# A change to a kernel

A Trainium2 kernel in raw Bass. Each change is traced through the code before it is run; then its result is given, and at the end why.

## The inputs

From the reference program:

~~~python
D_MODEL = 1024
BATCH = 1
SEQ = 256
DEPTH = 2
HEAD_DIM = 64
NSA_HEADS = 8
NSA_KV_HEADS = 2
NSA_GROUP = NSA_HEADS // NSA_KV_HEADS
MOBA_HEADS = 8
MIX_WIDTH = (NSA_HEADS + MOBA_HEADS) * HEAD_DIM
ROT_DIM = HEAD_DIM // 4
ROPE_THETA = 500000.0
CMP_LEN = 32
CMP_STRIDE = 16
CMP_HIDDEN = 256
SLC_BLOCK = 64
SLC_TOPN = 16
WINDOW = 512
MOBA_BLOCK = 256
MOBA_TOPK = 3
Q_BLOCK = 128
SLC_CHUNK = 128
MOBA_CHUNK = 32
D_FF = 2816
EPS = 1e-6
NEG = -1e30
FORCE_BONUS = 1e4
NSA_Q_COLS = NSA_HEADS * HEAD_DIM
NSA_KV_COLS = 3 * 2 * NSA_KV_HEADS * HEAD_DIM
NSA_GATE_COLS = NSA_HEADS * 3
MOBA_COLS = 3 * MOBA_HEADS * HEAD_DIM
IN_COLS = NSA_Q_COLS + NSA_KV_COLS + NSA_GATE_COLS + MOBA_COLS
RW_HEADS = 8
RW_HEAD_DIM = 64
RW_WIDTH = RW_HEADS * RW_HEAD_DIM
RW_DECAY_RANK = 64
RW_ICLR_RANK = 64
RW_GATE_RANK = 128
RW_COLS = 3 * RW_WIDTH + RW_DECAY_RANK + RW_ICLR_RANK + RW_GATE_RANK
RW_GN_EPS = 64e-5
RET_HEADS = 4
RET_QK_DIM = 64
RET_V_DIM = 128
RET_CHUNK = 128
def setup_inputs(seed=0):
    out = dict(first_inputs(seed))
    for name, value in second_inputs(seed + 1).items():
        if name != "x":
            out[name + "_2"] = value
    return out
def setup_inputs(seed=0):
    import zlib
    import numpy as np
    out = dict(_drawn_inputs(seed))
    spreads = {}
    factors = {'norm_ffn1': 3.579,
     'norm_mix': 4.318,
     'pos_ck': 8.0,
     'norm_ffn2': 4.128,
     'rw_w_up_2': 8.0,
     'rw_a0_2': 6.018,
     'rw_k_k_2': 4.867,
     'rw_k_a_2': 4.236,
     'rw_lnx_g_2': 5.402,
     'rw_lnx_b_2': 8.0,
     'sg_ln_g_2': 6.443,
     'sg_ln_b_2': 23.897,
     'ffn_conv_b_2': 4.942,
     'sg_b_2': 3.03}
    for name, (base, spread) in spreads.items():
        noise = np.random.default_rng([zlib.crc32(name.encode()), seed]).standard_normal(out[name].shape)
        drawn = base * np.exp(spread * noise) if base else spread * noise
        out[name] = __import__('jax').numpy.asarray(drawn.astype(out[name].dtype))
    for name, factor in factors.items():
        out[name] = (out[name] * factor).astype(out[name].dtype)
    return out
~~~

## The kernel

This version passes the check below. Parts that the changes do not touch are left out, as marked.

~~~python
from collections import Counter
from contextlib import ExitStack
import concourse.bass as bass
import numpy as np
from concourse import mybir
F32 = mybir.dt.float32
ALU = mybir.AluOpType
ACT = mybir.ActivationFunctionType
AX = mybir.AxisListType.X
P = 128
D = 1024
KT = D // P
S = 256
# ... lines 14 to 18 left out
DH = 64
NH = 8
# ... lines 21 to 23 left out
Q_COLS = NH * DH
KV_COLS = 6 * GROUPS * DH
GATE_COLS = NH * 3
IN_COLS = Q_COLS + KV_COLS + GATE_COLS + 3 * Q_COLS
MOBA_OFF = Q_COLS + KV_COLS + GATE_COLS
ROT = DH // 4
CMP_LEN, CMP_STRIDE, CMP_HID = 32, 16, 256
N_CMP = (S - CMP_LEN) // CMP_STRIDE + 1
CJ = CMP_LEN * DH // P
# ... lines 33 to 59 left out
    at, place = 0, {}
# ... lines 61 to 78 left out
def norm_scalar(act, c, ph, t, before=None):
    s, n0 = ph.s, ph.n0
    for half in range(2):
        n, cols = 2 * t + half, slice(half * D // 2, (half + 1) * D // 2)
# ... lines 83 to 101 left out
        cols = slice(half * D // 2, (half + 1) * D // 2)
# ... lines 103 to 129 left out
def turned_low_vector(dve, c, banks, ph, high, low):
    for b in range(2 * NT):
        dve.wait_ge(ph.s["hT_high"], ph.n0["hT_high"] + b + 1)
        bank, out = turned_block(c, banks, low, b)
        dve.tensor_tensor(out, bank, plain(turned_block(c, banks, high, b)[1]), ALU.subtract).then_inc(ph.s["hT_ready"], 1)
NORM_COUNTS = dict(sumsq_ready=4, sum_ready=2, root_ready=2, rstd_ready=2, h_ready=4, turned=4, hT_high=4, hT_ready=4)
# ... lines 136 to 151 left out
class FfnMemory:
    def __init__(self, at, name, place):
        part = KT * FF_W
        def block(kind, col):
            return at(f"{name}_{kind}_{col}", col, [P, part], F32R if "split" in kind else F32)[:]
        self.hT = at(f"{name}_hT_split", place["hT"], [P, 2, KT, S], F32R)
        self.act = at(f"{name}_act_split", place["act"], [P, 2, 2, 2, S], F32R)
        self.arrived = [[block(f"arrived_gate_up{slot}", col) for col in cols] for slot, cols in enumerate(place["arrived"])]
        self.arrived_down = block("arrived_down", place["arrived_down"])
        self.parts = [[[block(f"split_gate_up{slot}", col) for col in cols] for cols in place["parts"][slot]] for slot in range(2)]
        self.down_parts = [[block("split_down", col) for col in cols] for cols in place["down_parts"]]
        if "taps" in place:
            self.taps = at(f"{name}_taps", place["taps"], [P, 2, CONV_W])
def blocks(first, *shape):
    width = KT * FF_W
    if not shape:
        return first
    step = width * int(np.prod(shape[1:]))
    return [blocks(first + n * step, *shape[1:]) for n in range(shape[0])]
def ffn_phase(nc, c, phase, mem, gain, weights, factor=0.5, conv=None, turn_banks=FIRST_BANKS, same_as=None):
# ... lines 172 to 176 left out
    hT_parts, act_parts = mem.hT, mem.act
# ... lines 178 to 180 left out
    w = [[split(mem.parts if part < 2 else mem.down_parts, part, slot) for slot in range(2)] for part in range(3)]
    hT = (hT_parts[:, 0], hT_parts[:, 1])
    act_high, act_low = act_parts[:, 0], act_parts[:, 1]
    acts = c.work[:, 0:4 * S].rearrange("p (s f n) -> p s f n", s=2, f=2)
    if conv is not None:
        conv_buf = c.h[:].rearrange("p t (a b n) -> p t a b n", a=2, b=2)
        taps = mem.taps
# ... lines 188 to 193 left out
    def tap(slot, which, f, j):
        at = (which * 2 + f) * 4 + j
        return taps[:, slot, at:at + 1]
    def arrived(part, slot):
        return mem.arrived_down if part == 2 else mem.arrived[slot][part]
    def flat(a):
        return a.rearrange("p k n -> p (k n)")
    def sync(sp):
        def load_gu(i, slot, reuse):
            if reuse:
                sp.wait_ge(s["gu_split"], n0["gu_split"] + i * 2 - 2)
            for part in range(2):
                sp.dma_start(arrived(part, slot), weights[bass.ds(i * (3 * P) + part * P, P), :]
                             ).then_inc(s[gu_loaded[part][slot]], 16)
        def load_down(i, slot, reuse):
            if reuse:
                sp.wait_ge(s["down_split"], n0["down_split"] + i)
            sp.dma_start(arrived(2, slot), weights[bass.ds(i * (3 * P) + 2 * P, P), :]).then_inc(s["down"], 16)
        def load_taps(i, slot, reuse):
            if conv is not None:
                if reuse:
                    sp.wait_ge(s["act_ready"], n0["act_ready"] + i * 2 - 2)
                sp.dma_start(taps[:, slot], conv[bass.ds(i * P, P), :]).then_inc(taps_loaded[slot], 16)
# ... lines 217 to 241 left out
    def scalar(act):
        def high_part(i, slot, n_loads, reuse, part):
# ... lines 244 to 246 left out
            act.activation(flat(w[part][slot][0]), arrived(part, slot), ACT.Copy).then_inc(s["gu_high"], 1)
# ... lines 248 to 250 left out
        def high_down(i, slot, reuse):
# ... lines 252 to 254 left out
            act.activation(flat(w[2][slot][0]), arrived(2, slot), ACT.Copy).then_inc(s["down_high"], 1)
# ... lines 256 to 289 left out
        turned_high_scalar(act, c, turn_banks, ph, hT[0])
# ... lines 291 to 309 left out
    def low_part(dve, i, slot, part):
        dve.wait_ge(s["gu_high"], n0["gu_high"] + (i * 2 + part + (1 if ph.prev else 0)))
        high, low = w[part][slot]
        dve.tensor_tensor(flat(low), arrived(part, slot), plain(flat(high)), ALU.subtract).then_inc(s["gu_split"], 1)
# ... lines 314 to 318 left out
    def vector(dve):
# ... lines 320 to 322 left out
        def low_down(i, slot):
            dve.wait_ge(s["down_high"], n0["down_high"] + i + 1)
            high, low = w[2][slot]
            dve.tensor_tensor(flat(low), arrived(2, slot), plain(flat(high)), ALU.subtract).then_inc(s["down_split"], 1)
# ... lines 327 to 357 left out
        def first_gate(f, low_done):
            cols = slice(f * P, (f + 1) * P)
            value = arrived(0, 0).rearrange("p (k n) -> p k n", k=KT)[:, :, cols]
            high, low = (part[:, :, cols] for part in w[0][0])
            dve.tensor_copy(high, value).then_inc(s["first_high"], 1)
            dve.wait_ge(s["first_high"], n0["first_high"] + f + 1)
            dve.tensor_tensor(low, value, plain(high), ALU.subtract).then_inc(low_done, 1)
        if ph.prev:
            turned_low_vector(dve, c, turn_banks, ph, hT[0], hT[1])
        else:
# ... lines 368 to 371 left out
            turned_low_vector(dve, c, turn_banks, ph, hT[0], hT[1])
# ... lines 373 to 399 left out
    def tensor(pe):
# ... lines 401 to 403 left out
        def hidden(i, slot, first=False):
            for f in range(2):
                bank = c.ps[2 * slot + f]
                for part in range(2):
# ... lines 408 to 413 left out
                    high, low = w[part][slot]
                    for k in range(KT):
                        if first and f == 0 and part == 0 and k in (0, KT // 2):
                            pe.wait_ge(s["hT_ready"], n0["hT_ready"] + (3 if k == 0 else 4))
                        last = matmul3(pe, bank[:, part * S:(part + 1) * S],
                                       (high[:, k, f * P:(f + 1) * P], low[:, k, f * P:(f + 1) * P]),
                                       (hT[0][:, k, :], hT[1][:, k, :]), k == 0, k == KT - 1)
# ... lines 421 to 438 left out
        with pe.Fori(0, LOOPS - 1) as i:
            hidden(i * 2 + LOOP0, 1)
            down(i * 2 + LOOP0 - 1, 0)
            hidden(i * 2 + LOOP0 + 1, 0)
            down(i * 2 + LOOP0, 1)
        hidden(LAST - 1, 1)
        down(LAST - 2, 0)
        hidden(LAST, 0)
        pe.wait_ge(s["down_split"], n0["down_split"] + LAST)
        pe.wait_ge(s["act_ready"], n0["act_ready"] + 2 * LAST)
        for t in range(NT if conv is not None else 1):
            for half in range(2):
                for f in range(2):
                    down_bank(1, f, t, half, False, False)
        pe.wait_ge(s["down_split"], n0["down_split"] + N_CHUNK)
        pe.wait_ge(s["act_ready"], n0["act_ready"] + 2 * N_CHUNK)
        for half in range(2):
            down_bank(0, 0, 0, half, False, False)
            down_bank(0, 1, 0, half, False, True).then_inc(s["bank_done"], 1)
        for half in range(2):
            for f in range(2 if conv is None else 0):
                down_bank(1, f, 1, half, False, False)
            down_bank(0, 0, 1, half, False, False)
            down_bank(0, 1, 1, half, False, True).then_inc(s["bank_done"], 1)
    def free_gain(sp):
        sp.wait_ge(s["h_ready"], n0["h_ready"] + 2 * NT)
    def free_first(sp):
        sp.wait_ge(s["gu_split"], n0["gu_split"] + 2 * N_CHUNK)
    def free_down(sp):
        sp.wait_ge(s["down_split"], n0["down_split"] + N_CHUNK)
    def free_parts(act):
        act.wait_ge(s["hidden_ready"], n0["hidden_ready"] + 2 * N_CHUNK)
    even, odd = 16 * (N_CHUNK - N_CHUNK // 2), 16 * (N_CHUNK // 2)
    ph.counts = Counter(gain_loaded=16, gate0=even, up0=even, gate1=odd, up1=odd, down=16 * N_CHUNK, gu_split=2 * N_CHUNK,
                        down_high=N_CHUNK, down_split=N_CHUNK, down_done=N_CHUNK - 2, bank_done=2 * NT, residual_done=2 * NT,
                        **{name: 2 * N_CHUNK for name in "hidden_ready silu_ready product_ready act_high act_ready".split()},
                        **NORM_COUNTS)
    def count_first():
        ph.counts.update(dict(gu_high=2 * N_CHUNK) if ph.prev else dict(gu_high=2 * N_CHUNK - 1, first_high=2, first_low=1))
    ph.count_first = count_first
    ph.free_gain, ph.free_first, ph.free_second, ph.free_down, ph.free_parts = free_gain, free_first, free_first, free_down, free_parts
    ph.sync, ph.scalar, ph.vector, ph.tensor = sync, scalar, vector, tensor
    ph.vector_split, ph.vector_norm = vector_split, vector_norm
    return ph
RING = 3
UNIT = KT * 2 * P
class Ring:
    def __init__(self, ph, used, use_counts, arrived, parts):
        self.arrived, self.parts = arrived, parts
        self.s, self.n0, self.used, self.use_counts = ph.s, ph.n0, used, use_counts
    def load(self, sp, n, src):
        if n >= RING:
            sp.wait_ge(self.s["unit_split"], self.n0["unit_split"] + n - RING + 1)
        width = src.shape[1]
        sp.dma_start(self.arrived[n % RING][:, 0:width], src).then_inc(self.s[f"unit{n % RING}"], 16)
    def high(self, eng, n, width=UNIT, part=None):
        eng.wait_ge(self.s[f"unit{n % RING}"], self.n0[f"unit{n % RING}"] + 16 * (n // RING + 1))
        if n >= RING:
            eng.wait_ge(self.s[self.used], self.n0[self.used] + self.use_counts[n - RING])
        cols = slice(0, width) if part is None else slice(part * width // 4, (part + 1) * width // 4)
        eng.activation(self.parts[n % RING][0][:, cols], self.arrived[n % RING][:, cols], ACT.Copy
                       ).then_inc(self.s["unit_high"], 4 if part is None else 1)
    def low(self, eng, n, width=UNIT, part=None):
        slot = n % RING
        cols = slice(0, width) if part is None else slice(part * width // 4, (part + 1) * width // 4)
        eng.wait_ge(self.s["unit_high"], self.n0["unit_high"] + 4 * n + (4 if part is None else part + 1))
        last = eng.tensor_tensor(self.parts[slot][1][:, cols], self.arrived[slot][:, cols],
                                 plain(self.parts[slot][0][:, cols]), ALU.subtract)
        if part in (None, 3):
            last.then_inc(self.s["unit_split"], 1)
    def operand(self, n, first, width):
        return tuple(self.parts[n % RING][lo][:, first:first + width] for lo in range(2))
RING_NAMES = " unit0 unit1 unit2 unit_high unit_split"
def both(parts, *index):
    return tuple(parts[(slice(None), lo, *index)] for lo in range(2))
FIRST_BASE = 45568
N_JOBS = 22
JOBS_FIRST = 12
N_WORK = 3 * NT * 4 * NH + 3 * NT * P + NT * NH
W_UNIT = KT * (2 * P + GATE_COLS)
# ... lines 519 to 532 stand in the diff
    c.gates = at("gates", 22560, [P, NT, GATE_COLS])
    c.kc = at("k_cmp", 22608, [P, GROUPS, 16])
    c.vc = at("v_cmp_by_head", 22640, [P, NH, DH])
    widths = (UNIT, UNIT, W_UNIT)
    c.units_arrived = [at(f"mixer_arrived{n}", col, [P, w]) for n, (col, w) in enumerate(zip((23152, 25200, 43632), widths))]
    c.units_parts = [[at(f"mixer_parts{n}_{lo}", col + lo * w, [P, w], F32R)[:] for lo in range(2)] for n, (col, w) in enumerate(zip((27248, 31344, 35440), widths))]
    c.cos_part = c.work[:, 0:2 * S].rearrange("p (a n) -> p a n", a=2)
    c.kcols = c.h[:].rearrange("p t d -> p (t d)")[:, 0:2 * GROUPS * CJ * N_CMP].rearrange(
        "p (v g j n) -> p v g j n", v=2, g=GROUPS, j=CJ)
    hid_w = 2 * 2 * GROUPS * 16
    c.hid = c.work[:, 2 * S:2 * S + hid_w].rearrange("p (v f g n) -> p v f g n", v=2, f=2, g=GROUPS)
    c.hid_v = c.work[:, 2 * S + hid_w:2 * S + hid_w + 2 * NH * 16].rearrange("p (f g r n) -> p f g r n", f=2, g=GROUPS, r=REP)
Q_T, KS_T, KW_T, MQ_T, MK_T = 0, 4, 5, 6, 10
N_ROT = 14
CMP_T = N_ROT
N_TURNED = N_ROT + 4
W_IN = 4 * P + 4 * P + 2 * P + 2 * P + GATE_COLS + 3 * Q_COLS
WI_UNITS = [(n * 2 * P, 2 * P) for n in range(5)] + [(10 * P, 2 * P + GATE_COLS)]
WI_UNITS += [(12 * P + GATE_COLS + n * 2 * P, 2 * P) for n in range(6)]
def w_in_columns():
    def head(first, n):
        return list(range(first + n * DH, first + (n + 1) * DH))
    def kv(which):
        return Q_COLS + which * GROUPS * DH
    order = []
    for which in (0, 1):
        for g in range(GROUPS):
            order += head(kv(which), g) * 2
    for j in range(REP):
        order += head(0, j) + head(0, REP + j)
    for which in (2, 4, 3, 5):
        order += head(kv(which), 0) + head(kv(which), 1)
    order += range(kv(6), IN_COLS)
    assert len(order) == W_IN
    return order
def attention_units():
    units = []
    for t in range(NT):
        units += [(t, b, h) for b in (1, 2) for h in range(NH)]
    return units + [(t, 3, h) for t in range(NT) for h in range(NH)]
NSA_COUNTS = dict(gain_loaded=16, unit0=96, unit1=80, unit2=80, pos_loaded=32, wc1_loaded=32, wc2_loaded=64,
                  pad_ready=1, unit_high=64, copied=22, gelu_ready=1, exp_ready=48, pT_ready=48, cmp_exp=1,
                  oT_high=4, unit_split=16, kcols_ready=1, sin_done=14, rotated=14, repeated=1, masked=48,
                  kv_copied=2, cmp_masked=1, cmp_max_ready=1, cmp_shifted=1, cmp_kept=1, cmp_sum_ready=1,
                  norm_step=24, cmp_pT_ready=1, branch_read=6, nsa_done=2, oT_ready=4, nsa_added=2, moba_done=2,
                  residual_done=4, projected=23, swapped=14, hid_ready=1, scored=48, kv_ready=1, p_turned=48,
                  cmp_scored=4, added=48, cmp_turned=1, cmp_summed=2, o_turned=4, nsa_out=2, out_ready=4, **NORM_COUNTS)
def nsa_phase(nc, c, gain, w_in, pos, w_c1, w_c2, w_out, same_as=None):
    ph = Phase(nc, "nsa",
                                "gain_loaded pos_loaded wc1_loaded wc2_loaded projected copied swapped sin_done rotated "
                                "kcols_ready pad_ready hid_ready gelu_ready repeated kv_ready kv_copied cmp_scored cmp_masked "
                                "cmp_max_ready cmp_shifted cmp_exp cmp_kept cmp_sum_ready cmp_turned cmp_pT_ready cmp_summed "
                                "scored masked exp_ready p_turned pT_ready added norm_step branch_read nsa_done moba_done o_turned "
                                "oT_high oT_ready nsa_out nsa_added out_ready residual_done" + NORM_NAMES + RING_NAMES, same_as)
    s, n0 = ph.s, ph.n0
    jobs = [(j // 2, j % 2 * P, "plain", CMP_T + j) for j in range(4)]
    jobs += [(2 + j // 2, j % 2 * P, "rotate", Q_T + j) for j in range(4)]
    jobs += [(4, 0, "rotate", KS_T), (4, P, "rotate", KW_T), (5, 0, "tokens", 0), (5, 0, "tokens", 1)]
    jobs += [(6 + j // 2, j % 2 * P, "rotate", MQ_T + j) for j in range(8)]
    jobs += [(10 + half, 0, "values", 1 + half) for half in range(2)]
    N_IN = len(WI_UNITS)
    N_UNITS = N_IN + KT // 2
    assert len(jobs) == N_JOBS
    last_job = [max(i for i, job in enumerate(jobs) if job[0] == u) for u in range(N_IN)]
    ring = Ring(ph, "projected", [last + 1 for last in last_job] + [N_JOBS + 1], c.units_arrived, c.units_parts)
    rotated_jobs = [i for i, j in enumerate(jobs) if j[2] == "rotate"]
    at = 0
    def scratch(n):
        nonlocal at
        at += n
        return c.attention[:, at - n:at]
    units = attention_units()
    N_ATT = len(units)
    LAG = 3
    scores = [scratch(S) for _ in range(3)]
    probs = [scratch(S) for _ in range(LAG + 1)]
    probsT = [scratch(S) for _ in range(3)]
    low = scratch(NT * 4 * NH)
    total = scratch(NT * 4 * NH)
    weight = scratch(NT * 4 * NH)
    cs, cp, cpT = scratch(NT * P), scratch(NT * P), scratch(NT * P)
    c_low = scratch(NT * NH)
    parts = [c.branch_rows[:, b] for b in range(3)]
# ... lines 616 to 651 left out
    PIECE_AT = {u: p for p, u in enumerate(u for u in range(MOBA) if u % 4 != 3)}
# ... lines 653 to 662 left out
    def sync(sp):
        prev, before = ph.prev.s, ph.prev.n0
        ph.prev.free_gain(sp)
        load_gain(sp, c, gain, s["gain_loaded"])
        at = 0
        sp.wait_ge(prev["gu_split"], before["gu_split"] + 2 * N_CHUNK - 2)
        for n in range(N_IN):
            ring.load(sp, n, w_in[:, at:at + width(n)])
            at += width(n)
            if n == RING:
                sp.wait_ge(prev["bank_done"], before["bank_done"] + 2 * NT)
                for kv in range(2):
                    sp.dma_start(c.pos[:, kv, :], pos[kv].rearrange("(j u) d -> (u d) j", u=2),
                                 allow_slow_non_contiguous=True).then_inc(s["pos_loaded"], 16)
            if n in (4, 5):
                sp.dma_start(c.wc1[:, n - 4], w_c1[n - 4].rearrange("(j p) n -> p j n", p=P)).then_inc(s["wc1_loaded"], 16)
            if n == 5:
                for kv in range(2):
                    for u in range(2):
                        sp.dma_start(c.wc2[:, kv, :, u], w_c2[kv].rearrange("(j p) n -> p j n", p=P)).then_inc(s["wc2_loaded"], 16)
# ... lines 683 to 687 left out
    def scalar(act):
# ... lines 689 to 704 left out
        def exponent(u):
            keys = (units[u][0] + 1) * P
            col = column(*units[u])
# ... lines 708 to 710 left out
            act.activation(probs[u % (LAG + 1)][:, 0:keys], scores[u % 3][:, 0:keys], ACT.Exp, scale=-1.0,
                           bias=low[:, col:col + 1], accum_out=total[:, col:col + 1]).then_inc(s["exp_ready"], 1)
# ... lines 713 to 718 left out
        def o_high(n):
# ... lines 720 to 722 left out
            act.activation(c.hT_parts[:, 0, ks, t * P:(t + 1) * P], o_bank(n)[:].rearrange("p (k n) -> p k n", k=4),
# ... lines 724 to 728 left out
        turned_high_scalar(act, c, FIRST_BANKS, ph, c.hT_parts[:, 0])
# ... lines 730 to 755 left out
    def vector(dve):
# ... lines 757 to 764 left out
        def low_after(i):
            unit = jobs[i][0]
            if i == last_job[unit]:
                ring.low(dve, unit + RING, width(unit + RING))
# ... lines 769 to 777 left out
        def key_columns():
            dve.wait_ge(s["copied"], n0["copied"] + 4)
            dve.wait_ge(s["pos_loaded"], n0["pos_loaded"] + 32)
            for v in range(2):
                for g in range(GROUPS):
                    raw = c.raw[:, CMP_T + 2 * v + g, :].rearrange("p (m j r) -> p r j m", r=2, j=8)
                    for half in range(2):
                        rows = slice(half * DH, (half + 1) * DH)
                        for jh in range(2):
                            js = slice(8 * jh, 8 * jh + 8)
                            add = c.pos[rows, v, js].unsqueeze(2).to_broadcast([DH, 8, N_CMP])
# ... lines 789 to 818 left out
        def compressed_sums():
# ... lines 820 to 824 left out
            for t in range(NT):
                col = column(t, 0, 0)
                last = dve.tensor_reduce(total[:, col:col + NH], cp4[:, t], AX, ALU.add)
# ... lines 828 to 848 left out
        def read_branch(t, b):
            if b == 0:
                dve.wait_ge(s["cmp_summed"], n0["cmp_summed"] + t + 1)
            dve.tensor_tensor(parts[b].rearrange("p (h d) -> p h d", d=DH),
# ... lines 853 to 855 left out
        def sum_branches(t):
            dve.wait_ge(s["branch_read"], n0["branch_read"] + BRANCH_ORDER.index((t, 2)) + 1)
            step(dve.tensor_tensor(parts[0], parts[0], parts[1], ALU.add))
            dve.tensor_tensor(o[:, t, 0:Q_COLS], parts[0], parts[2], ALU.add).then_inc(s["nsa_done"], 1)
        def moba(t):
# ... lines 861 to 864 left out
            dve.tensor_tensor(o[:, t, Q_COLS:].rearrange("p (h d) -> p h d", d=DH),
                              sum_bank(t, 3)[:].rearrange("p (h d) -> p h d", d=DH), wts, ALU.mult).then_inc(s["moba_done"], 1)
        def mask(u):
            t, b, h = units[u]
            keys = (t + 1) * P
            col = column(t, b, h)
# ... lines 871 to 873 left out
            dve.tensor_tensor_reduce(scores[u % 3][:, 0:keys], score_place(u), c.causal[:, S - keys:S],
                                     -SCALE, 3e38, ALU.add, ALU.min, low[:, col:col + 1]).then_inc(s["masked"], 1)
        def o_low(n):
            t, ks = o_part(n)
            dve.wait_ge(s["oT_high"], n0["oT_high"] + n + 1)
            oT_high, oT_low = both(c.hT_parts, ks, slice(t * P, (t + 1) * P))
            dve.tensor_tensor(oT_low, o_bank(n)[:].rearrange("p (k n) -> p k n", k=4), plain(oT_high), ALU.subtract
                              ).then_inc(s["oT_ready"], 1)
        turned_low_vector(dve, c, FIRST_BANKS, ph, c.hT_parts[:, 0], c.hT_parts[:, 1])
        for n in range(1, RING):
            ring.low(dve, n, width(n))
# ... lines 885 to 891 left out
        for u in range(N_STEPS):
# ... lines 893 to 904 left out
            if u - 1 in SPLIT_AT:
                unit, part = SPLIT_AT[u - 1]
                ring.low(dve, unit, width(unit), part)
# ... lines 908 to 935 left out
    def tensor(pe):
# ... lines 937 to 950 left out
        def turned_job(i, ks):
            unit, col, _, _ = jobs[i]
            n_cols = WI_UNITS[unit][1]
            for k in ks:
                if i == 0 and k == KT // 2:
                    pe.wait_ge(s["hT_ready"], n0["hT_ready"] + 4)
                last = matmul3(pe, job_bank(i)[:, 0:S], ring.operand(unit, k * n_cols + col, P), both(c.hT_parts, k),
                               k == 0, k == KT - 1)
            return last
        def token_job(i, t, ks, first):
            unit = jobs[i][0]
            n_cols = WI_UNITS[unit][1]
            for k in ks:
                last = matmul3(pe, job_bank(i)[:, first:first + n_cols], both(c.hT_parts, k, slice(t * P, (t + 1) * P)),
                               ring.operand(unit, k * n_cols, n_cols), k == 0, k == KT - 1)
            return last
        def hidden_columns(v, f):
# ... lines 968 to 971 left out
            for j in range(CJ):
                last = pe.matmul(out, c.wc1[:, v, j, f * P:(f + 1) * P], c.kcols[:, v, :, j, :],
                                 start=(j == 0), stop=(j == CJ - 1))
# ... lines 975 to 1000 left out
        def compressed_kv():
# ... lines 1002 to 1004 left out
            for f in range(2):
                pe.matmul(kv_bank[:, KV_K:KV_K + GROUPS * 16], c.wc2[:, 0, f].rearrange("p u d -> p (u d)"),
                          c.hid[:, 0, f], start=(f == 0), stop=(f == 1))
            for f in range(2):
                last = pe.matmul(kv_bank[:, KV_V:KV_V + DH], c.hid_v[:, f].rearrange("p g r n -> p (g r n)"),
                                 c.wc2[:, 1, f, 0, :], start=(f == 0), stop=(f == 1))
# ... lines 1011 to 1071 left out
        def out_rows(t, k, half):
# ... lines 1073 to 1082 left out
            last = matmul3(pe, out_bank(t, k, half)[:], both(c.hT_parts, k, slice(t * P, (t + 1) * P)),
# ... lines 1084 to 1125 left out
    def vector_split(dve):
        ring.low(dve, 0, width(0))
# ... lines 1128 to 1154 left out
        self.of = {key: self.sb[:, at:at + n] for key, (at, n) in place.items()}
# ... lines 1156 to 1207 left out
def first_block(nc, c, c2, a, start, tables2, out):
    def ffn(l, name, same_as=None, **banks):
        return ffn_phase(nc, c, "ffn", c.ffn, a[f"norm_{name}"][l], a[name][l], same_as=same_as, **banks)
# ... lines 1211 to 1214 left out
        before.nxt, ph.prev = ph, before
    first_map(nc, c)
    ffn1 = ffn(0, "ffn1")
# ... lines 1218 to 1221 left out
    ffn2 = ffn(0, "ffn2", ffn1, turn_banks=(3, 7, 5, 6))
# ... lines 1223 to 1225 left out
    ffn3 = ffn(1, "ffn1", ffn2)
# ... lines 1227 to 1229 left out
    ffn4 = ffn(1, "ffn2", ffn3, turn_banks=(3, 7, 5, 6))
# ... lines 1231 to 1235 left out
    def rw_project(l):
        return rw_project_phase(nc, c2, a["norm1_g_2"][l], a["w_in_2"][l], a["vectors"][l], a["rw_w_up_2"][l],
                                a["rw_a_up_2"][l], a["rw_g_up_2"][l], halves[l], a["mix_w"][l],
                                (c2.first_arrived, c2.units_arrived)[l], (c2.first_parts, c2.units_parts)[l],
# ... lines 1240 to 1315 left out
        sp.dma_start(rows, gain.unsqueeze(0).to_broadcast([P, D])).then_inc(s["gain_loaded"], 16)
    def vector_norm(dve, t):
        inverse_root(dve, c, ph, t)
        if t == 0:
            dve.wait_ge(s["gain_loaded"], 16)
        for half in range(2):
            cols = slice(half * D // 2, (half + 1) * D // 2)
            dve.scalar_tensor_tensor(c.x[:, t, cols], c.x[:, t, cols], c.stat[:, 4 + t:5 + t], rows[:, cols],
                                     ALU.mult, ALU.mult).then_inc(s["residual_done"], 1)
    ph.load, ph.vector_norm = load, vector_norm
    return ph
RW_W, RW_GATE = 512, 128
HALF = RW_W // NT
RW_T = 14
PAIRS = 4
RW_COLS = RW_T * P
RET_H, RET_V = 4, 128
RET_OFF = RW_COLS
SG_OFF = RET_OFF + 2 * RET_H * DH + 2 * RET_H * RET_V
SG_W = 512
GATE_OFF = SG_OFF + 2 * SG_W
BR_W, N_BRANCH = 512, 3
DECAY = float(np.exp(-0.5))
LEVELS = 7
UNITS = 2 * NH
MIX_COLS = KT * P + 4 * P
PROJECT_COLS = [512, 768, 1536, 0, 256, 1024, 1280] + list(range(RET_OFF, GATE_OFF, 2 * P))
CONV_W = 16
def second_constants():
    c = {}
    half = DH // 2
    inv = (1.0 / (np.float32(10000.0) ** np.linspace(0.0, 1.0, half, dtype=np.float32))).astype(np.float32)
    ang = np.arange(S, dtype=np.float32)[:, None] * inv[None, :]
    cos, sin, swap = np.ones((P, S), np.float32), np.zeros((P, S), np.float32), np.zeros((P, P), np.float32)
    for base in (0, DH):
        for i in range(half):
            for d, src, sign in ((base + i, base + i + half, -1), (base + i + half, base + i, 1)):
                cos[d], sin[d] = np.cos(ang[:, i]), sign * np.sin(ang[:, i])
                swap[src, d] = 1
    c["ret_swap"], c["ret_cos"], c["ret_sin"] = swap, cos, sin
    gamma = 1.0 - 2.0 ** (-5.0 - np.arange(RET_H))
    j, i = np.arange(P)[:, None], np.arange(S)[None, :]
    for h in range(RET_H):
        first = np.where(i >= j, gamma[h] ** np.maximum(i - j, 0), 0)
        c[f"ret_decay{h}"] = np.concatenate([first, first[:, :P]], 1).astype(np.float32)
    s, t = np.arange(P)[:, None], np.arange(P)[None, :]
    before, until = (s < t).astype(np.float32), (s <= t).astype(np.float32)
    c["rw_mask"] = np.concatenate([before, until, before, until], 1)
    c["rw_mask_t"] = np.ascontiguousarray(before.T)
    for level in range(LEVELS):
        b = 2**level
        low = ((s // (2 * b) == t // (2 * b)) & (s % (2 * b) >= b) & (t % (2 * b) < b)).astype(np.float32)
        c[f"level{level}"] = low
    c["level0_t"] = np.ascontiguousarray(c["level0"].T)
    c["same_head"] = (s // DH == t // DH).astype(np.float32)
    c["head_pair"] = (s // DH == np.arange(2)[None, :]).astype(np.float32)
    c["rw_eps"] = np.full((P, 1), 64e-5, np.float32)
    c["ones"] = np.ones((P, P), np.float32)
    return c
SECOND_BASE = 58112
def second_map(nc, c):
    def at(name, col, shape, dtype=F32):
        return nc.alloc_sbuf_tensor_at(name, shape, dtype, offset=SECOND_BASE + 4 * col)
    c.hT_parts = at("normed_T_parts", 0, [P, 2, KT, S], F32R)
    c.vecs = at("vectors", 4096, [P, 40])
    c.mu, c.w0, c.a0, c.k_k, c.k_a, c.r_k = (c.vecs[:, a:b] for a, b in
                                             ((0, 14), (14, 18), (18, 22), (22, 26), (26, 30), (30, 34)))
    c.low_rank = at("low_rank", 4136, [P, 2 * RW_W])
    c.vt = at("rw_v_tokens", 5160, [P, NT, RW_W])
    c.ret_rot = at("ret_rot", 6184, [P, 4, S])
    c.ret_v = at("ret_v", 7208, [P, NT, RET_H * RET_V])
    c.ret_g = at("ret_g", 8232, [P, NT, RET_H * RET_V])
    c.st = at("row_stats", 9256, [P, 64])
    kept = at("rw_kept", 9320, [P, 4, PAIRS * S])
    c.gt = at("rw_g_tokens", 13416, [P, NT, RW_W])
    c.bonus = at("rw_bonus", 14440, [P, NT, NH])
    c.rw_small = at("rw_small", 14456, [P, 3, PAIRS, NT])
    LOCAL = 14480
    local = at("rw_local", LOCAL, [P, 8, PAIRS * S])
    c.rw = [local[:, n] for n in range(6)] + [kept[:, n] for n in range(4)] + [local[:, n] for n in (6, 7)]
# ... lines 1396 to 1422 stand in the diff
    def __init__(self, c, s, layer):
        self.arrived, self.parts, self.s, self.layer = c.half_arrived, c.half_parts, s, layer
    def loads_of(self, n):
        in_layer = len(range(n % RING, N_HALF_UNITS, RING))
        return 16 * (self.layer * in_layer + n // RING + 1)
    def split_of(self, n):
        return self.layer * N_HALF_UNITS + n + 1
    def used_of(self, n):
        return self.layer * (N_HALF_UNITS - RING) + n + 1
    def load(self, sp, n, src):
        if n >= RING:
            sp.wait_ge(self.s["half_split"], self.split_of(n - RING))
        sp.dma_start(self.arrived[n % RING], src).then_inc(self.s[f"half{n % RING}"], 16)
    def high(self, act, n):
        act.wait_ge(self.s[f"half{n % RING}"], self.loads_of(n))
        if n >= RING:
            act.wait_ge(self.s["used"], self.used_of(n - RING))
        act.activation(self.parts[n % RING][:, 0], self.arrived[n % RING], ACT.Copy).then_inc(self.s["half_high"], 1)
    def low(self, dve, n):
        dve.wait_ge(self.s["half_high"], self.split_of(n))
        high, low = both(self.parts[n % RING])
        dve.tensor_tensor(low, self.arrived[n % RING], plain(high), ALU.subtract).then_inc(self.s["half_split"], 1)
    def operand(self, n, first, width):
        return tuple(self.parts[n % RING][:, lo, first:first + width] for lo in range(2))
def rw_project_phase(nc, c, gain, w_in, vecs, w_up, a_up, g_up, halves, mix_w, arrived, parts, half_after):
    ph = Phase(nc, "rw_project", "gain_loaded vecs_loaded low_loaded "
                               "projected copied keep_ready mixed "
                               "thin_ready small_ready z_ready act_step kk_ready heads_summed norm_ready "
                               "swapped rotated v_turned v_copied rk_ready bonus_ready g_ready "
                               "dve_step centred exps_ready" + NORM_NAMES + RING_NAMES)
    s = ph.s
    jobs = [(n // 2, n % 2 * P, "rw", to) for n, to in enumerate(
        [(K_, j) for j in range(4)] + [("thin", j) for j in range(2)] + [(which, j) for which in (R_, V_) for j in range(4)])]
    jobs += [(7 + j // 2, j % 2 * P, "ret", j) for j in range(4)]
    jobs += [(9 + n, 0, kind, n % 2) for n, kind in enumerate("ret_v ret_v ret_g ret_g sg_u sg_u sg_v sg_v".split())]
    N_UNITS = len(PROJECT_COLS)
    last_job = [max(i for i, job in enumerate(jobs) if job[0] == u) for u in range(N_UNITS)]
    ring = Ring(ph, "projected", [last + 1 for last in last_job], arrived, parts)
    mu_of = {K_: 4, R_: 0, V_: 8, "thin": 12}
    N_RW = 14
    rw = c.rw
    rw3 = [a.rearrange("p (j n) -> p j n", j=PAIRS) for a in rw]
    rw4 = [a.rearrange("p (j c n) -> p j c n", j=PAIRS, c=NT) for a in rw]
    kr = c.kr.rearrange("p j c (x n) -> p j c x n", x=2)
    sg = c.h[:].rearrange("p t (x n) -> p t x n", x=2)
    own = c.st[:, 0:N_RW]
    def mixed_place(to):
        which, j = to
        return c.thin[:, j, :] if which == "thin" else rw3[which][:, j]
    def mix_column(to):
        m = mu_of[to[0]] + to[1]
        return slice(m, m + 1)
    def sync(sp):
        prev, before = ph.prev.s, ph.prev.n0
        ph.prev.free_gain(sp)
        load_gain(sp, c, gain, s["gain_loaded"])
        sp.wait_ge(prev["hidden_ready"], before["hidden_ready"] + 2 * N_CHUNK - 2)
        for n in range(N_UNITS):
            ring.load(sp, n, w_in[n * P:(n + 1) * P, :])
            if n == 1:
                sp.wait_ge(prev["down_split"], before["down_split"] + N_CHUNK)
                sp.wait_ge(prev["act_ready"], before["act_ready"] + 2 * N_CHUNK)
                sp.dma_start(c.vecs[:, 0:34], vecs).then_inc(s["vecs_loaded"], 16)
                if ph.final:
                    ph.final.load(sp)
                    ph.tables.load(sp)
                sp.wait_ge(prev["bank_done"], before["bank_done"] + 2 * NT)
            if n == 2:
                sp.dma_start(c.low_rank[0:DH, 0:RW_W], w_up).then_inc(s["low_loaded"], 16)
                sp.dma_start(c.low_rank[DH:P, 0:RW_W], a_up).then_inc(s["low_loaded"], 16)
                sp.dma_start(c.low_rank[:, RW_W:], g_up).then_inc(s["low_loaded"], 16)
        for n, unit in enumerate(half_after):
            sp.wait_ge(s["unit_split"], unit + 1)
            halves.load(sp, n, mix_w[n * P:(n + 1) * P, :])
    def scalar(act):
        act.wait_ge(ph.prev.s["gu_split"], ph.prev.n0["gu_split"] + 2 * N_CHUNK)
        n_early = 1
        for n in range(n_early):
            ring.high(act, n)
        root_table(act, c)
# ... lines 1503 to 1506 left out
        turned_high_scalar(act, c, FIRST_BANKS, ph, c.hT_parts[:, 0])
# ... lines 1508 to 1564 left out
    def vector(dve):
# ... lines 1566 to 1571 left out
        def low_after(i):
            n = jobs[i][0] + RING
            if i == last_job[jobs[i][0]] and n < N_UNITS:
                ring.low(dve, n)
        dve.wait_ge(s["vecs_loaded"], 16)
        dve.tensor_scalar(own, c.mu, -1.0, 1.0, ALU.mult, ALU.add).then_inc(s["keep_ready"], 1)
        turned_low_vector(dve, c, FIRST_BANKS, ph, c.hT_parts[:, 0], c.hT_parts[:, 1])
        for n in range(1, RING):
            ring.low(dve, n)
# ... lines 1581 to 1664 left out
        for n in range(RING):
            halves.low(dve, n)
    def tensor(pe):
        turn_tensor(pe, c, FIRST_BANKS, ph)
        pe.wait_ge(s["hT_ready"], 3)
        def project(lo, hi, after=None):
            for i in range(lo, hi):
                unit, col, kind, to = jobs[i]
# ... lines 1673 to 1678 left out
                if kind in ("rw", "ret"):
                    for k in range(KT):
                        if i == 0 and k == KT // 2:
                            pe.wait_ge(s["hT_ready"], 4)
                        last = matmul3(pe, bank[:, 0:S], ring.operand(unit, k * S + col, P), both(c.hT_parts, k),
                                       k == 0, k == KT - 1)
                else:
                    for t in range(NT):
                        for k in range(KT):
                            last = matmul3(pe, bank[:, t * S:(t + 1) * S], both(c.hT_parts, k, slice(t * P, (t + 1) * P)),
# ... lines 1689 to 1741 left out
    def vector_split(dve):
        ring.low(dve, 0)
# ... lines 1744 to 1756 left out
HALF_UNIT = D
# ... lines 1758 to 1768 left out
def scan_mix_phase(nc, c, lnx_g, lnx_b, sg_ln_g, sg_ln_b, sg_w, sg_b, ring, mix_w):
# ... lines 1770 to 1782 left out
    kr, pairs_of, a_rows, z, x = c.kr, c.pairs_of, c.a_rows, c.z, c.z_t
    low, inner = c.low[:], c.inner[:]
    sc = low[:, :, 0:384]
    ws = inner[:, 0].rearrange("p (g n) -> p g n", g=4)
    wsT = c.work[:, 0:RW_W].rearrange("p (g n) -> p g n", g=4)
    sq = a_rows[:, NH:].rearrange("p (t u) n -> p t (u n)", t=NT)
# ... lines 1789 to 1794 left out
    rhs = (c.rhs0[:], low[:, 0])
    w_rows = (low[:, 1], inner[:, 0])
    rows = a_rows.rearrange("p u n -> p (u n)")
# ... lines 1798 to 1803 left out
    QUADS = UNITS // 4
    TOTAL = (LEVELS - 1) * QUADS
    BOTH = (LEVELS - 2) * QUADS
    place = {piece: m for m, piece in enumerate(PIECES)}
# ... lines 1808 to 1823 left out
    def sync(sp):
        sp.dma_start(ws, sg_w.rearrange("g i j -> i g j")).then_inc(s["ws_loaded"], 16)
        for i, v in enumerate((sg_ln_g, sg_ln_b)):
# ... lines 1827 to 1829 left out
        for n in range(RING, N_HALF_UNITS):
            ring.load(sp, n, mix_w[n * P:(n + 1) * P, :])
            if n == 8:
                sp.wait_ge(s["sg_done"], NT)
                for i, v in enumerate((lnx_g, lnx_b)):
                    sp.dma_start(lnx[:, i], v.unsqueeze(0).to_broadcast([P, RW_W])).then_inc(s["lnx_loaded"], 16)
    def gpsimd(pool):
        pool.memset(pairs_of[:, 0:NH], 0.0).then_inc(s["zeroed"], 1)
        pool.memset(a_rows[:, 0:NH], 0.0).then_inc(s["zeroed"], 1)
# ... lines 1839 to 1842 left out
        pool.memset(a_rows[:, NH:], 0.0).then_inc(s["zeroed"], 1)
    def scalar(act):
# ... lines 1845 to 1859 left out
        def branch_high(i):
            t = i % NT
            act.wait_ge(s["y_turned"], i + 1)
            act.activation(c.y_parts[:, 0, i // NT, :, t * P:(t + 1) * P], branch_bank(i), ACT.Copy).then_inc(s["y_high"], 1)
# ... lines 1864 to 1940 left out
    def vector(dve):
# ... lines 1942 to 1947 left out
        def after(m):
# ... lines 1949 to 1956 left out
            if m + RING < N_HALF_UNITS:
                ring.low(dve, m + RING)
# ... lines 1959 to 1972 left out
        def keep_rows(ch):
            dve.wait_ge(s["zeroed"], 4 if ch else 2)
            dve.wait_ge(s["eye_t_ready"], ch + 1)
            for e in range(2):
                q, bank = ch * 2 + e, bank4(2 + e)
                dve.wait_ge(s["scored_t"], ch + 1)
                dve.copy_predicated(quad(a_rows, q), c.rw_mask_t.bitcast(mybir.dt.uint32).unsqueeze(1)
# ... lines 1980 to 1982 left out
        def branch_low(i):
            t = i % NT
            dve.wait_ge(s["y_high"], i + 1)
            high, low_part = both(c.y_parts, i // NT, slice(None), slice(t * P, (t + 1) * P))
# ... lines 1987 to 1994 left out
        def mask(n):
# ... lines 1996 to 2001 left out
            dve.tensor_tensor(low[:, n % 2].rearrange("p (u n) -> p u n", u=4), quad(a_rows, q), m, ALU.mult
# ... lines 2003 to 2152 left out
    def tensor(pe):
        def gate(m):
# ... lines 2155 to 2168 left out
            for k in range(KT):
                last = matmul3(pe, bank[:, at:at + S], ring.operand(m, k * P, P), both(c.hT_parts, k), k == 0, k == KT - 1)
            last.then_inc(used, 1)
        def branches(m):
# ... lines 2173 to 2177 left out
            for b in range(2):
                for k in range(4):
                    last = matmul3(pe, c.ps[1][:, b * S:(b + 1) * S], ring.operand(m, (b * 4 + k) * P, P),
                                   both(c.y_parts, b, k), k == 0, k == 3)
# ... lines 2182 to 2303 left out
        pe.wait_ge(s["kept"], UNITS)
        for i, which in enumerate((BH, KH)):
# ... lines 2306 to 2308 left out
        def inner_product(n):
# ... lines 2310 to 2317 left out
            for i in range(4):
                last = pe.matmul(c.ps[2 + n % 2][:, i * P:(i + 1) * P], low[:, n % 2, i * P:(i + 1) * P],
# ... lines 2320 to 2419 left out
def second_block(nc, c, a, out, halves, rw_project):
    for l in range(DEPTH):
# ... lines 2422 to 2424 left out
        conv_ffn = ffn_phase(nc, c, "conv_ffn", c.conv_ffn, a["norm2_g_2"][l], a["conv_ffn"][l], 1.0, a["conv"][l])
        last = l + 1 == DEPTH
        project = final_norm_phase(nc, c, "final", a["final_g_2"], out) if last else rw_project(l + 1)
        scan_mix.nxt, conv_ffn.prev = conv_ffn, scan_mix
        conv_ffn.nxt, project.prev = project, conv_ffn
        with nc.Block() as block:
            @block.sync
            def _(sp):
                scan_mix.sync(sp)
                conv_ffn.sync(sp)
# ... lines 2435 to 2439 left out
            def _(act):
                scan_mix.scalar(act)
                conv_ffn.scalar(act)
                project.scalar(act)
            @block.vector
            def _(dve):
                scan_mix.vector(dve)
                conv_ffn.vector(dve)
# ... lines 2448 to 2450 left out
            def _(pe):
                scan_mix.tensor(pe)
                conv_ffn.tensor(pe)
                if not last:
                    project.tensor(pe)
        end_phases(nc, scan_mix, conv_ffn, project)
# ... lines 2457 to 2463 left out
def laid_out(a):
# ... lines 2465 to 2470 left out
    a["w_in"] = np.concatenate([by_partition(w_in[:, :, col:col + n]) for col, n in WI_UNITS], 2)
# ... lines 2472 to 2487 left out
    a["mix_w"] = np.concatenate([half.reshape(DEPTH, P, HALF_UNIT) for half in halves], 1)
    a["w_in_2"] = np.concatenate([by_partition(a["w_in_2"][:, :, col:col + 2 * P]) for col in PROJECT_COLS], 1)
# ... lines 2490 to 2494 left out
    a["conv_ffn"] = chunked(up[:, :, :D_FF], up[:, :, D_FF:], a.pop("ffn_w_down_2"))
# ... lines 2496 to 2508 left out
~~~

## The check

Each version is built for the chip and then run in the instruction-level simulator with its race detector on. The run must end, and the outputs must be finite and agree with the reference within bounds. A version can fail by a data race, a semaphore race, a deadlock, NaN or inf, wrong values, a read of memory that it has not written, or a refusal by the build. The simulator fills memory that was never written with NaN and refuses most reads of bytes that still belong to an earlier tile.

## Change 1, to the kernel above

~~~diff
--- before.py
+++ after.py
@@ -519,14 +519,14 @@
 def first_map(nc, c):
     def at(name, col, shape, dtype=F32):
         return nc.alloc_sbuf_tensor_at(name, shape, dtype, offset=FIRST_BASE + 4 * col)
-    c.ffn = FfnMemory(at, "ffn", dict(hT=0, act=4096, arrived_down=6144, arrived=(blocks(9168, 2), blocks(23152, 2)),
-                                      parts=(blocks(13264, 2, 2), blocks(27248, 2, 2)), down_parts=blocks(35440, 2, 2)))
-    c.hT_parts = at("mixer_T_parts", 0, [P, 2, KT, S], F32R)
-    c.wc1 = at("w_cmp1", 4096, [P, 2, CJ, CMP_HID])
-    c.attention = at("attention", 4096, [P, 10 * S + N_WORK])
-    c.branch_rows = at("branch_rows", 4096 + 10 * S + N_WORK, [P, 3, Q_COLS])
-    c.wc2 = at("w_cmp2", 12288, [P, 2, 2, 2, DH])
-    c.pos = at("pos", 12800, [P, 2, CJ])
+    c.ffn = FfnMemory(at, "ffn", dict(hT=32, act=4128, arrived_down=6176, arrived=(blocks(9200, 2), blocks(23152, 2)),
+                                      parts=(blocks(13296, 2, 2), blocks(27248, 2, 2)), down_parts=blocks(35440, 2, 2)))
+    c.hT_parts = at("mixer_T_parts", 32, [P, 2, KT, S], F32R)
+    c.wc1 = at("w_cmp1", 4128, [P, 2, CJ, CMP_HID])
+    c.attention = at("attention", 4128, [P, 10 * S + N_WORK])
+    c.branch_rows = at("branch_rows", 4128 + 10 * S + N_WORK, [P, 3, Q_COLS])
+    c.wc2 = at("w_cmp2", 12320, [P, 2, 2, 2, DH])
+    c.pos = at("pos", 43632 + W_UNIT, [P, 2, CJ])
     c.raw = at("raw", 12832, [P, N_TURNED, S])
     c.rot = at("rot", 17440, [P, N_ROT, S])
     c.vtok = at("v_tokens", 21024, [P, NT, 2 * P + Q_COLS])
@@ -1396,27 +1396,27 @@
     c.kr = kept[:, 2:4].rearrange("p a n -> p (a n)").rearrange("p (j c n) -> p j c n", j=PAIRS, c=NT)
     c.ret_raw = at("ret_raw", LOCAL + 8192, [P, 4, S])
     c.thin = at("thin", LOCAL + 9224, [P, 2, S])
-    c.units_arrived = [at(f"rw_project_arrived{n}", col, [P, UNIT])[:] for n, col in enumerate((36504, 38552, 40600))]
+    c.units_arrived = [at(f"rw_project_arrived{n}", col, [P, UNIT])[:] for n, col in enumerate((36560, 38608, 40656))]
     c.units_parts = [[at(f"rw_project_parts{n}_{lo}", col, [P, UNIT], F32R)[:] for lo, col in enumerate(cols)]
-                     for n, cols in enumerate(((24216, 26264), (28312, 34456), (30360, 32408)))]
-    c.first_arrived = [at(f"first_project_arrived{n}", col, [P, UNIT])[:] for n, col in enumerate((28312, 40600, 36504))]
+                     for n, cols in enumerate(((24272, 26320), (28368, 34512), (30416, 32464)))]
+    c.first_arrived = [at(f"first_project_arrived{n}", col, [P, UNIT])[:] for n, col in enumerate((28368, 40656, 36560))]
     c.first_parts = [[at(f"first_project_parts{n}_{lo}", col, [P, UNIT], F32R)[:] for lo, col in enumerate(cols)]
-                     for n, cols in enumerate(((24216, 26264), (38552, 34456), (30360, 32408)))]
+                     for n, cols in enumerate(((24272, 26320), (38608, 34512), (30416, 32464)))]
     c.pairs_of = at("pairs", LOCAL, [P, UNITS, 3 * P])[:]
     c.z_t = at("inverse_T", LOCAL + 6144, [P, UNITS, P])[:]
     c.inner = at("inner", LOCAL + 8192, [P, 2, 512])
     c.rhs0 = at("rw_rhs", LOCAL + 9216, [P, RW_W])
-    c.z = at("inverse", 37528, [P, UNITS, P])[:]
-    c.low = at("level_rows", 39576, [P, 2, 512])
-    c.a_rows = at("a_rows", 34456, [P, UNITS, P])[:]
-    c.y_parts = at("branches_T", 26264, [P, 2, 2, 4, S], F32R)
-    c.half_arrived = [at(f"mix_arrived{n}", col, [P, HALF_UNIT])[:] for n, col in enumerate((40600, 41624, 36504))]
-    c.half_parts = [at(f"mix_parts{n}", col, [P, 2, HALF_UNIT], F32R) for n, col in enumerate((30360, 32408, 24216))]
+    c.z = at("inverse", 37584, [P, UNITS, P])[:]
+    c.low = at("level_rows", 39632, [P, 2, 512])
+    c.a_rows = at("a_rows", 34512, [P, UNITS, P])[:]
+    c.y_parts = at("branches_T", 26320, [P, 2, 2, 4, S], F32R)
+    c.half_arrived = [at(f"mix_arrived{n}", col, [P, HALF_UNIT])[:] for n, col in enumerate((40656, 41680, 36560))]
+    c.half_parts = [at(f"mix_parts{n}", col, [P, 2, HALF_UNIT], F32R) for n, col in enumerate((30416, 32464, 24272))]
     c.y_rw_parts = at("rw_T_parts", 7208, [P, 2, 4, S], F32R)
     c.merged_parts = at("merged_parts", LOCAL, [P, 2, KT, S], F32R)
-    c.conv_ffn = FfnMemory(at, "conv_ffn", dict(hT=18576, act=40600, arrived=(blocks(8192, 2), blocks(26264, 2)), arrived_down=12288,
-                                                parts=(blocks(0, 2, 2), ((36504, 38552), (24216, 34456))),
-                                                down_parts=((14480, 16528), (30360, 32408)), taps=22672))
+    c.conv_ffn = FfnMemory(at, "conv_ffn", dict(hT=18560, act=40656, arrived=(blocks(8272, 2), blocks(26320, 2)), arrived_down=12368,
+                                                parts=(blocks(80, 2, 2), ((36560, 38608), (24272, 34512))),
+                                                down_parts=((14464, 16512), (30416, 32464)), taps=22672))
 R_, K_, V_, A_, LW, KK, BH, KH, KR, KR2, E1, E2 = range(12)
 class HalfUnits:
     NAMES = "half0 half1 half2 half_high half_split used"
~~~

### Trace

1. The hunks in order, no judgement yet.
 - First map: `hT`, `act`, `arrived_down`, slot 0 of `arrived` and `parts`, `mixer_T_parts`, `w_cmp1`, `attention`, `branch_rows` and `w_cmp2` move up 32 columns. `pos` moves from 12800 to `43632 + W_UNIT`. `raw`, `rot`, `vtok`, slot 1 and `down_parts` stay.
 - Second map, upper buffers: unit and half-unit arrivals and parts, `z`, `low`, `a_rows` and `y_parts` move up 56.
 - `conv_ffn`: slot 0 parts, slot 0 arrivals and `arrived_down` move up 80; slot 1, its second down pair and `act` move up 56; `hT` and the first down pair move down 16; `taps` stays.
 - No semaphore, bank, shape or loop changes.

2. Space at the top. `W_UNIT` = 8*(256+24) = 2240, so `pos` is 45872..45904 (32 columns). Its last byte is at 45568 + 4*45904 = 229184, against 224 KiB = 229376. The old top was 45568 + 4*45872 = 229056. The Trainium skill's SBUF page reserves descriptor scratch, but the passing layout already reaches 229056, so that reserve does not sit there for this build. The second map's top is column 42704, or 58112 + 170816 = 228928. Both fit within the physical size.

3. First map by itself.
 - `hT` 32..4128, `act` ..6176, `arrived_down` ..8224, slot 0 arrivals 9200..13296, slot 0 parts 13296..21488.
 - `wc1` holds 2*16*256 = 8192 columns, 4128..12320; `wc2` 12320..12832, ending where `raw` begins.
 - `attention` is 2560+976 = 3536 columns, 4128..7664; `branch_rows` 7664..9200.
 
 Buffers alive together stay disjoint here.

4. Does anything own the new `pos` bytes? `units_arrived[2]` is 43632..45872 and ends exactly there. In second-map terms `pos` is 45872-3136 = 42736, above 42704. Its DMA still waits `bank_done`, and `key_columns` still waits `pos_loaded` +32 before reading. The writer and the name match.

5. Slot 0 FFN buffers moved while `raw`, `rot` and `vtok` stayed, so is a fresh piece overwritten too early?
 - The arrival end goes 13264 to 13296, both in `raw` tile 1 (13088..13344). Gate high ends at 15344, tile 9 as before; up high at 17392, tile 17 as before; gate low at 19440, rot tile 7 as before.
 - Up low ends at 21488, so it covers `vtok` offsets up to 464 instead of 432. That adds MoBA head 3, token tile 0 (offsets 448..464).
 - Up low also covers rot tile 13, a MoBA key tile which the last score units read (`MK_T` = 10, `N_ROT` = 14). With `LAG = 3`, unit 43's value product, which is head 3 at t=1, plausibly comes after unit 47's scores. The nsa `free_*` bodies and the step loop are left out, so this is a residual risk without a printed fault.

6. First map to second map. Second column x is first column x+3136.
 - `first_arrived` lands at 31504..33552, 43792..45840 and 39696..41744. Unit 0's parts land at 27408..31504.
 - The loads wait `hidden_ready` + 2*11-2 = 20, so chunk 9, the last in slot 1, is finished. Slot 1 parts are 27248..35440 and contain both unit 0's arrival and its parts. Unit 1's arrival lies above 43632, where the FFN has nothing. Unit 2 loads after `bank_done`, over the down parts.
 - Unit 1's parts, 41744..43792 and 37648..39696, touch both down pairs. `n_early = 1` leaves their write to code after the early part; the visible order then has `turned_high_scalar`, behind the normalised residual. Some lines there are left out.
 - `vecs` (7232..7272) lies in `arrived_down`, and its DMA waits `down_split` for all 11 chunks. Tables below column 3136 overlap `hT`, whose last reads precede the awaited `act_ready`.

7. Second map, upper part: is the +56 shift uniform?
 - half parts 24272..26320, `y_parts` 26320..30416, half parts 30416..34512, `a_rows` 34512..36560, half arrived 36560..37584, `z` ..39632, `low` ..40656, halves ..42704.
 - The conv blocks use the same boundaries: 24272, 26320, 30416, 32464, 34512, 36560, 38608, 40656.
 
 Every alias within this part is unchanged. Below it `thin` ends at 24216, leaving a gap.

8. `conv_ffn` slot 0 at +80: gate high 80..2128, up high 2128..4176, gate low 4176..6224, up low 6224..8272, arrivals 8272..12368, `arrived_down` 12368..14416.
 - Up high now covers `vecs` 4096..4136. The printed reads of it (`c.mu`) are in `rw_project`, in the preceding block. The next load of `vecs` waits `act_ready` +22, after slot 0's last hidden product.
 - Up low now reaches `y_rw_parts` low (8232..8272). That tensor is 2*4*256 = 2048 columns, 7208..9256. The gate arrival for the same chunk covers 8272..9256, the rest of that low part including the first k's remaining tokens, so its DMA already has to follow those reads, and up low follows on DVE.
 - `arrived_down` takes `gt` up to column 488 of tile t=1 instead of 408, now touching head 7. The reads of `gt` are left out. A read covering the whole tile row would change nothing.
 - `own` at 9256 is written after `vecs_loaded`, which follows all `act_ready`; slot 0's last splits are done.

9. Down pair at 14464..18560: `rw_small` is 14456..14480, so 16 columns overlap newly. The same high block covers `merged_parts` from 14480, read by PE at the end of the mix. The merge depends on the scan that consumes `rw_small`, so a write safe for the merged operand also follows those reads. The next `rw_project` makes these values after its own projection, past `bank_done`.

10. `hT` 18560..22656 now overlaps the last 16 columns of `merged_parts` (..18576): low, k=7, tokens 240..255, used for t=1. Could t=0's transposed write land while PE still multiplies t=1? The write follows transposes issued in `conv_ffn.tensor(pe)`, after all of `scan_mix.tensor(pe)`. The Trainium skill's TensorE page says MATMULs start and complete in program order, so a completed transpose implies those reads finished. `hT` ends at 22656, below `taps` 22672; the first down pair ends exactly at 18560.

11. Operand legality: the shifts keep 4-byte alignment and change no partitions, so quadrants are untouched.

12. Weighing. No printed line gives a certain fault. The riskiest access is the new `hT` write over merged tokens, closed by PE program order through `conv_ffn.tensor(pe)`. The remaining doubts are `vtok` head 3 and the tail of `gt`, both behind left-out waits; if one failed it would be a data race. The forecast is that the version passes.

Verdict before the run: it passes the check (chance of passing: 86 in 100).

### Result

The version passed the check. It also gave the right result on a Trainium2 chip.

## Why change 1 passed

A near version failed with a data race:

~~~text
RaceCondition: Single-core race (core 0)
WRITE(branch_rows_74) without proper synchronization with prior op WRITE(ffn_arrived_gate_up0_9168_54) that updates ffn_gate0 to 112, but this WRITE only waited on ffn_gate0 >= 96. The prior op is SDMA packets on HWDGE queue of SP (qSPDynamicHW) engines 0,1,2,3,4,5,6,7,8,9,10,11,12,13,14,15 (#64 on engine 0).
Prior Instruction I-296 :  SP DMACopy wait:S[nsa_rotated]>=14 out=[dt.float32@ffn_arrived_gate_up0_9168_54_set:[[2048, 128], [1, 2048]]] in=[dt.float32@in_ffn2_set:[[2048, 128], [1, 2048]]] queue=qSPDynamicHW mode=Copy oob_is_err=True cce_op=AluOpType.bypass single_packet=False ant_dge_precooked=True  update:S[ffn_gate0]+=16
[cut]
~~~

From that version to this one:

~~~diff
--- before.py
+++ after.py
@@ -520,5 +520,5 @@
     def at(name, col, shape, dtype=F32):
         return nc.alloc_sbuf_tensor_at(name, shape, dtype, offset=FIRST_BASE + 4 * col)
-    c.ffn = FfnMemory(at, "ffn", dict(hT=32, act=4128, arrived_down=6176, arrived=(blocks(9168, 2), blocks(23152, 2)),
+    c.ffn = FfnMemory(at, "ffn", dict(hT=32, act=4128, arrived_down=6176, arrived=(blocks(9200, 2), blocks(23152, 2)),
                                       parts=(blocks(13296, 2, 2), blocks(27248, 2, 2)), down_parts=blocks(35440, 2, 2)))
     c.hT_parts = at("mixer_T_parts", 32, [P, 2, KT, S], F32R)
~~~

The tightest boundary is the end of `branch_rows` against the first slot-0 gate arrival. `N_WORK` is 192 + 768 + 16 = 976, so `branch_rows` starts at 4128 + 2560 + 976 = 7664. Its 3*512 = 1536 columns end at 9200, where `arrived=(blocks(9200, 2)` begins. They share no byte.

The near version kept `blocks(9168, 2)` after the buffers below had moved up 32, so 9168..9200 (128 bytes per partition) belonged to both. Its message names the pair: I-296 loads `in_ffn2` into `ffn_arrived_gate_up0_9168_54` after waiting only for `nsa_rotated` >= 14. The write to `branch_rows_74` had waited for `ffn_gate0` >= 96, which is the first FFN's six even chunks, while the new load raises it to 112. The writer is likely `read_branch(t, 2)`, since the overlap is the last 32 columns of `parts[2]`.

The rule, from the message, is that a DMA's write and a later write by another engine to the same bytes need a wait between them. The early prefetch has none and, by the code, needs none while the regions only touch. The original layout also met exactly, at 9168. For this version both the simulator check and the chip run gave the right result.

The trace in hindsight. The forecast was right. Step 3 decided it: it computed `branch_rows` as 7664..9200 and the arrivals from 9200, the exact boundary that the near version crossed by 32 columns. It did not mention the early load that makes this boundary critical, and step 12 ranked the `hT` overlap with `merged_parts` as riskier. Steps 5, 6, 8 and 9 rested partly on left-out lines: the `free_*` bodies and step loop, the work before unit 1's split, the reads of `gt`, and the last use of `rw_small`. The pass shows that the race detector found nothing at `vtok` head 3, the tail of `gt` or the other new overlaps. The correct chip run alone does not prove those orders.

To carry over. When a hand-placed memory map is shifted, recompute each buffer's end from its shape and compare it with the start of the next one, first where a prefetch for a later phase is issued on an early wait.
